# A change to a kernel

A Trainium2 kernel in raw Bass. Each change is traced through the code before it is run; then its result is given, and at the end why.

## The inputs

From the reference program:

~~~python
D_MODEL = 1024
BATCH = 1
SEQ = 256
DEPTH = 2
GRID_W = 64
CTX_LEN = 256
HEAD_DIM = 64
ATTN_HEADS = 8
KV_HEADS = 2
Q_PER_KV = ATTN_HEADS // KV_HEADS
ATTN_WIDTH = ATTN_HEADS * HEAD_DIM
KV_WIDTH = KV_HEADS * HEAD_DIM
WINDOW = 128
BLOCK = 128
FOURIER_GROUPS = 4
FOURIER_GROUP_DIM = 64
FOURIER_WIDTH = FOURIER_GROUPS * FOURIER_GROUP_DIM
CONV_GROUPS = 4
CONV_WIDTH = 256
CONV_TAPS = 3
MIX_WIDTH = ATTN_WIDTH + FOURIER_WIDTH + CONV_WIDTH
PROJ_SIZES = (ATTN_WIDTH, KV_WIDTH, KV_WIDTH, ATTN_WIDTH,
              FOURIER_WIDTH, FOURIER_WIDTH,
              CONV_WIDTH, CONV_WIDTH, CONV_WIDTH, CONV_WIDTH)
PROJ_WIDTH = 2 * ATTN_WIDTH + 2 * KV_WIDTH + 2 * FOURIER_WIDTH + 4 * CONV_WIDTH
ROPE_FREQS = HEAD_DIM // 4
ROPE_BASE = 10000.0
NORM_EPS = 1e-6
N_EVEN = (DEPTH + 1) // 2
N_ODD = DEPTH // 2
N_MOD = 9
D_FF = 2816
EPS = 1e-6
DA_HEADS = 4
DA_HD = 64
DA_VD = 2 * DA_HD
ML_HEADS = 4
ML_QK = 64
ML_V = 128
ML_CONV = 3
GLA_HEADS = 4
GLA_K = 128
CHUNK = 64
def setup_inputs(seed=0):
    out = dict(first_inputs(seed))
    for name, value in second_inputs(seed + 1).items():
        if name != "x":
            out[name + "_2"] = value
    return out
def setup_inputs(seed=0):
    import zlib
    import numpy as np
    out = dict(_drawn_inputs(seed))
    spreads = {}
    factors = {'b_mod': 3.092,
     'sink': 21.561,
     'conv_b': 8.0,
     'mlstm_conv_b_2': 3.831,
     'mlstm_norm_g_2': 3.322}
    for name, (base, spread) in spreads.items():
        noise = np.random.default_rng([zlib.crc32(name.encode()), seed]).standard_normal(out[name].shape)
        drawn = base * np.exp(spread * noise) if base else spread * noise
        out[name] = jnp.asarray(drawn.astype(out[name].dtype))
    for name, factor in factors.items():
        out[name] = (out[name] * factor).astype(out[name].dtype)
    return out
~~~

## The kernel

This version passes the check below. Parts that the changes do not touch are left out, as marked.

~~~python
import math
from contextlib import ExitStack
import numpy as np
import concourse.bass as bass
from concourse import mybir
F32 = mybir.dt.float32
U32 = mybir.dt.uint32
F32R = mybir.dt.float32r
ALU = mybir.AluOpType
ACT = mybir.ActivationFunctionType
AX = mybir.AxisListType
P = 128
D = 1024
KC = D // P
SEQ = 256
CTX = 256
NT = SEQ + CTX
TT = NT // P
DEPTH = 2
# ... lines 20 to 26 left out
FC = D_FF // P
# ... lines 28 to 32 left out
CHUNK = 64
# ... lines 34 to 36 left out
RING = 4
LEAD = 2
FH = FC // 2
SEG = 256
NEG = -1.0e30
def shape_constants():
# ... lines 43 to 49 left out
    for p in range(P):
        axis, half, f = (p % 64) // 32, (p % 32) // 16, p % 16
# ... lines 52 to 75 left out
    same = s // CHUNK == tq // CHUNK
# ... lines 77 to 96 left out
        self.kind, self.rises, self.kw, self.start = kind, rises, kw, {}
    def at(self, name, k=0):
        return self.start.get(name, 0) + k
def gemm_rises(n, per, evac, fed, sumsq):
    r = {"unit_done": n * per, "w_hi": n * per - (0 if fed else LEAD)}
    r["w_ready"] = r["w_hi"]
    for j in range(4):
        r[f"bank_free{j}"] = len(range(j // 2, n, 2)) if evac == "tok" else len(range(j, n, 4))
    if evac == "swiglu":
        r["g_hi_ready"] = r["g_ready"] = n // 2
    if sumsq:
        r["sq_ready"] = r["sq_used"] = n
        r["sums_clear"] = 1
    return r
def plan():
# ... lines 112 to 120 stand in the diff
    def norm(mode, nt, n=0, **kw):
        r = {"ms_sum": 1, "rms_ready": 1, "rstd_ready": 1}
        if mode == "pre":
            r.update({"t_ready": KC, "hi_ready": KC, "h_ready": KC})
        else:
            r["normed"] = KC * (nt // SEQ)
        add("norm", r, mode=mode, nt=nt, n=n, **kw)
    def feed(after=None):
        add("feed", {"w_hi": LEAD, "w_ready": LEAD}, after=after)
# ... lines 130 to 163 stand in the diff
    add("load", {"tokens_T": 8, **{f"bank_free{b}": 1 for b in range(8)}}, which=1)
# ... lines 165 to 179 stand in the diff
            gemm(w, 0, 8, "copy", dst=0)
            gemm(w, 1024, 2, "tok", dst=0)
            gemm(w, 1536, 4, "copy", dst=8)
            gemm(w, 2048, 2, "tok", dst=512)
            gemm(w, 2560, 4, "copy", dst=12, fed=False)
# ... lines 185 to 192 left out
            gemm(("even_w_out_2", 0), 0, 8, "resid", l=l, g=1, sumsq="resid")
        else:
            gemm(w, 0, 4, "copy", tok=(0, SEQ), dst=0)
            gemm(w, 512, 4, "copy", dst=4)
            gemm(w, 1024, 4, "tok", dst=0)
            gemm(w, 2048, 8, "copy", tok=(0, SEQ), dst=8, fed=False)
            add("odd", {"lr_done": 1, "lr_sb": 1, "z_done": 8, "z_sb": 8, "la_ln": 2, "cums": 8,
                        "c_exp": 8, "ckd": 8, "ckd_T": 8, "ckd_sb": 8, "st_done": 8, "st_sb": 8,
                        "x_exp": 8, "x_in": 8, "xkd_T": 8, "xkd_sb": 8, "a_done": 8, "a_sb": 8,
                        "u_done": 24, "u_sb": 24, "o_done": 1, "o_sb": 4, "r_silu": 1, "hsq": 4, "hsum": 4, "hms": 4, "hrms": 4,
# ... lines 203 to 209 stand in the diff
    for p in ph:
        p.start = dict(total)
        for k, v in p.rises.items():
            total[k] = total.get(k, 0) + v
    return ph, total
def build_program(nc, t, const, out):
    phases, total = plan()
    seen = {}
    with ExitStack() as stack:
        def sb(name, shape, dt=F32):
            return stack.enter_context(nc.sbuf_tensor(name, shape, dt))
        sizes = {"resid": KC * NT, "big": 24 * NT, "hT": KC * NT, "mixT": KC * NT, "vtok": TT * D, "stage": STAGE * KC * P,
                 "scr": 2 * RING * KC * P, "modw": 2 * KC * SEG}
# ... lines 223 to 227 left out
        sb("stretch", [P, sum(sizes.values())])
        def over(name, base, at, shape, dt=F32):
            return nc.alloc_sbuf_tensor_at(name, shape, dt, offset=base_of[base] + 4 * at)
        resid = over("resid", "resid", 0, [P, KC, NT])
        big = over("big", "big", 0, [P, 24 * NT])
        big3 = big[:, :].rearrange("p (c n) -> p c n", n=NT)
# ... lines 234 to 238 left out
        modw = over("modw", "modw", 0, [P, 2, KC, SEG])
        h_hi = over("h_hi", "hT", 0, [P, KC, NT], F32R)
        h_lo = over("h_lo", "mixT", 0, [P, KC, NT], F32R)
        g_hi = over("g_hi", "big", 0, [P, 12, NT], F32R)
        g_lo = over("g_lo", "big", 12 * NT, [P, 12, NT], F32R)
        w_hi = over("w_hi", "scr", 0, [P, RING, KC, P], F32R)
        w_lo = over("w_lo", "scr", 4096, [P, RING, KC, P], F32R)
        modb = sb("modb", [P, 2, SEG])
        modr = sb("modr", [P, 2, SEG])
# ... lines 248 to 252 left out
        svec = sb("svec", [P, 2, KC, 32])
        modT = [sb(f"modT{i}", [P, 24 if i < 2 else 72, 2]) for i in range(4)]
        modA = [sb(f"modA{i}", [P, 2 if i < 2 else 6, KC, 2]) for i in range(4)]
# ... lines 256 to 258 left out
        sg = work[:, 2560:3584].rearrange("p (s n) -> p s n", n=NT)
        gt = work[:, 3584:4096]
# ... lines 261 to 272 left out
        ps = stack.enter_context(nc.psum_tensor("ps", [P, 8, BANK], F32))
        sems = {}
        def S(name):
            if name not in sems:
                sems[name] = stack.enter_context(nc.semaphore(name))
            return sems[name]
        def up(ins, name, times=1, by=1):
            seen[name] = seen.get(name, 0) + times * by
            return ins.then_inc(S(name), by)
        def C(name):
            a, n = CONST_COLS[name]
            return cst[:, a:a + n]
        for n in list(total) + ["consts_in", "tokens_in", "zeroed", "eps_set", "dve_chain", "act_chain", "out_written"]:
            S(n)
        w_full = [S(f"w_full{s}") for s in range(STAGE)]
        mod_full = [S(f"mod_full{s}") for s in range(2)]
        ident = C("ident")
        ropeC, ropeS = C("rope")[:, 0:SEQ], C("rope")[:, SEQ:2 * SEQ]
        dftn = C("dftn").rearrange("p (t c n) -> p t c n", t=2, c=2)
        wmask = C("wmask").rearrange("p (t k) -> p t k", t=2)
        mmask = C("mmask").rearrange("p (d t k) -> p d t k", d=2, t=2)
        gmask = C("gmask").rearrange("p (d k) -> p d k", d=2)
        restart = C("restart").rearrange("p (d k) -> p d k", d=2)
        onesPP = ones[:, 0:P]
        xstage = vtok[:, :, :]
# ... lines 298 to 300 left out
        block = stack.enter_context(nc.Block())
        def weight(key):
            w = t[key[0]]
            for i in key[1:]:
                w = w[i]
            return w
        def evacuated(eng, p):
# ... lines 308 to 313 stand in the diff
                full -= 1
            if full > 1:
                with eng.Fori(0, full) as i:
                    yield i, range(step), full
            elif full == 1:
# ... lines 319 to 324 stand in the diff
                x = j * k["per"] + s + LEAD
                if rounds > 1 or k["fed"] or i * k["step"] * k["per"] + x < k["n"] * k["per"]:
                    yield x
        def sp_setup(eng, p):
            loads = 0
# ... lines 330 to 359 left out
                eng.dma_start(wgla[32 * d:32 * d + 16, :], t["gla_w_gate_2"][d]).then_inc(S("consts_in"), 16)
            loads += 2 + 8 + 4
            assert loads == CONST_LOADS
        CONST_LOADS = 33
        def sp_load(eng, p):
# ... lines 365 to 388 stand in the diff
                            eng.wait_ge(S("w_ready"), i * (step * per) + (u - STAGE + 1))
                        rows = slice(k["row0"], k["row0"] + KC)
                        if k["evac"] == "swiglu":
                            col = i * (2 * P) + (k["col0"] + (j // 2) * P + (j % 2) * D_FF)
                        elif k["evac"] == "tok":
                            col = i * (4 * P) + (k["col0"] + (2 * j + s) * P)
                        else:
                            col = i * (4 * P) + (k["col0"] + j * P)
                            first = k["row0"] + sum(ks[:s])
                            rows = slice(first, first + ks[s])
                        eng.dma_start(stage[:, u % STAGE, 0:rows.stop - rows.start, :], w3[:, rows, bass.ds(col, P)]).then_inc(w_full[u % STAGE], 16)
        def sp_store(eng, p):
            for tile in range(2):
                for half in range(2):
                    eng.wait_ge(S("out_sb"), 2 * tile + half + 1)
                    eng.dma_start(out[tile * P:(tile + 1) * P, half * 512:half * 512 + 512],
                                  vtok[:, tile, half * 512:half * 512 + 512]).then_inc(S("out_written"), 16)
            eng.wait_ge(S("out_written"), 64)
        mm, tr = nc.tensor.matmul, nc.tensor.transpose
        def pe_setup(eng, p):
            eng.wait_ge(S("consts_in"), 16 * CONST_LOADS)
            up(tr(ps[:, 0, 0:120], rows1[:, :], ident[0:120, 0:120]), "rows_T")
# ... lines 411 to 417 stand in the diff
                eng.wait_ge(S("normed"), p.at("normed"))
            evacuated(eng, p)
# ... lines 420 to 447 stand in the diff
            if p.at("rms_ready"):
                eng.wait_ge(S("rms_ready"), p.at("rms_ready"))
            up(mm(ps[:, 7, 0:nt], onesPP, sqsum[:, 0:nt], start=True, stop=True), "ms_sum")
        W_X = (("hi", "hi"), ("hi", "lo"), ("lo", "hi"))
        def pe_gemm(eng, p):
            k = p.kw
            a, b = k["tok"]
            ks, u0, per, step, evac = k["ks"], p.at("unit_done"), k["per"], k["step"], k["evac"]
# ... lines 456 to 490 stand in the diff
                for half in range(2):
                    for c in range(4):
                        last = tr(ps[:, 2 * tile + half, c * P:(c + 1) * P], hT[:, half * 4 + c, tile * P:(tile + 1) * P], ident)
                    up(last, "out_T")
# ... lines 495 to 500 left out
        def act_setup(eng, p):
# ... lines 502 to 504 left out
            for blk in range(2):
                up(act(svec[:, blk, :, 0:2], cols1[:, 16 * blk:16 * blk + 16].rearrange("p (v k) -> p k v", v=2), ACT.Silu), "s_ready")
        def act_load(eng, p):
            a = 0 if p.kw["which"] == 0 else SEQ
            for c in range(1, KC, 2):
                eng.wait_ge(S("tokens_T"), p.at("tokens_T", c + 1))
                up(act(resid[:, c, a:NT], ps[:, c, a:NT], ACT.Copy), f"bank_free{c}")
        def act_squares(eng, p):
# ... lines 513 to 515 left out
            if p.kw["after"] == "post" or p.at("normed"):
                eng.wait_ge(S("normed"), p.at("normed") - (KC * (nt // SEQ) if p.kw["after"] == "post" else 0))
            for c in range(KC):
                if p.kw["after"] == "load":
                    eng.wait_ge(S(f"bank_free{c}"), p.at(f"bank_free{c}"))
                else:
                    eng.wait_ge(S("normed"), p.at("normed") + (c + 1 - KC) * (nt // SEQ))
# ... lines 523 to 527 left out
        def act_norm(eng, p):
# ... lines 529 to 533 left out
            if mode == "pre":
                m = 2 * p.kw["block"] + p.kw["l"]
                for c in range(KC):
                    eng.wait_ge(S("t_ready"), p.at("t_ready", c + 1))
                    for v in range(nt // SEQ):
                        sh = modT[m][:, p.kw["n"] * 24 + c, v:v + 1]
                        cols = slice(v * SEQ, (v + 1) * SEQ)
                        last = act(h_hi[:, c, cols], tnorm[:, c % 3, cols], ACT.Identity, bias=sh, scale=1.0)
                    up(last, "hi_ready")
        def act_split(eng, u, i=0, turn=0, rounds=1):
            eng.wait_ge(w_full[u % STAGE], i * (16 * turn // STAGE) + (16 * (u // STAGE) + 16))
            if u >= RING:
                eng.wait_ge(S("unit_done"), i * turn + (u - RING + 1))
            up(act(w_hi[:, u % RING], stage[:, u % STAGE], ACT.Copy), "w_hi", rounds)
        def act_feed(eng, p):
            if p.kw["after"]:
                eng.wait_ge(S(p.kw["after"]), p.at(p.kw["after"]))
            for s in range(LEAD):
                act_split(eng, p.at("unit_done") + s)
# ... lines 553 to 555 left out
        def act_gemm(eng, p):
            k = p.kw
            a, b = k["tok"]
            n = b - a
            u0, per, step, evac = p.at("unit_done"), k["per"], k["step"], k["evac"]
            turn = per * step
            for i, js, rounds in turns(eng, k["n"], step, peel=not k["fed"]):
                for j in js:
                    for x in splits(p, i, j, rounds):
                        act_split(eng, u0 + x, i, turn, rounds)
                    if evac == "swiglu" and j % 2 == 0:
                        eng.wait_ge(S("unit_done"), i * turn + (u0 + j + 1))
                        eng.wait_ge(S(f"bank_free{j + 1}"), p.at(f"bank_free{j + 1}") + i)
                        up(act(sg[:, j // 2, 0:n], ps[:, j, 0:n], ACT.Silu), f"bank_free{j}", rounds)
# ... lines 570 to 576 stand in the diff
                        eng.wait_ge(S(f"bank_free{j}"), p.at(f"bank_free{j}") + i + 1)
                        src = big[:, :] if k["sumsq"] == "big" else resid[:, :, :].rearrange("p c n -> p (c n)")
                        act_square(eng, p, src[:, bass.ds(i * (4 * NT) + j * NT, n)], i, j, rounds)
        def tok_out(j, half):
            return ps[:, 2 * j + half, :].rearrange("p (a n) -> p a n", n=SEQ)
        def tok_dst(k, i, j, half):
            return vtok[:, 2 * half:2 * half + 2, bass.ds(i * (2 * SEQ) + (k["dst"] + j * SEQ), SEQ)]
        def gemm_dst(k, i, j, n):
            return big[:, bass.ds(i * (4 * NT) + (k["dst"] + j) * NT, n)]
# ... lines 586 to 590 left out
        V = nc.vector
# ... lines 592 to 595 left out
        def dve_setup(eng, p):
            for z in (svec[:, :, :, :], wfbd[:, :, :], modb[:, :, :], wgate[:, :, :], gateb[:, :], wlr[:, :, :]):
# ... lines 598 to 600 left out
            for i, (dst, n) in enumerate(((cols1, 120), (cols2, 47))):
                eng.wait_ge(S("rows_T"), i + 1)
                up(V.tensor_copy(dst[:, :], ps[:, i, 0:n]), "rows_sb")
            eng.wait_ge(S("consts_in"), 16 * CONST_LOADS)
            eng.wait_ge(S("rows_sb"), 2)
            link(V.tensor_scalar(nsink[:, :], sinkb[:, :], -1.0, None, ALU.mult))
        def dve_load(eng, p):
            a = 0 if p.kw["which"] == 0 else SEQ
# ... lines 609 to 624 stand in the diff
            evacuated(eng, p)
            def gcol(at):
                return cols1[:, at:at + KC].unsqueeze(2).broadcast_to([P, KC, 2])
            T, A = modT[m], modA[m]
            if blk == 0:
# ... lines 630 to 636 stand in the diff
            eng.wait_ge(S("mod_ready"), p.at("mod_ready", 1))
        def dve_norm(eng, p):
            nt, mode = p.kw["nt"], p.kw["mode"]
            eng.wait_ge(S("rms_ready"), p.at("rms_ready", 1))
            up(V.reciprocal(rstd[:, 0:nt], rms[:, 0:nt]), "rstd_ready")
            eng.wait_ge(S("rstd_ready"), p.at("rstd_ready", 1))
            halves = [slice(v * SEQ, (v + 1) * SEQ) for v in range(nt // SEQ)]
            if mode != "final":
                m = 2 * p.kw["block"] + p.kw["l"]
            def scaled(c):
                if c >= 3:
                    eng.wait_ge(S("h_ready"), p.at("h_ready", c - 2))
                for v, cols in enumerate(halves):
                    last = V.scalar_tensor_tensor(tnorm[:, c % 3, cols], resid[:, c, cols], modA[m][:, 2 * p.kw["n"] if p.kw["block"] else 0, c, v:v + 1],
                                                  rstd[:, cols], ALU.mult, ALU.mult)
                up(last, "t_ready")
            def low_part(c):
                eng.wait_ge(S("hi_ready"), p.at("hi_ready", c + 1))
                for v, cols in enumerate(halves):
                    sh = modT[m][:, p.kw["n"] * 24 + c, v:v + 1]
                    last = V.scalar_tensor_tensor(h_lo[:, c, cols], tnorm[:, c % 3, cols], sh, h_hi[:, c, cols].bitcast(F32), ALU.add, ALU.subtract)
                up(last, "h_ready")
# ... lines 659 to 665 left out
            for c in range(KC):
                for v, cols in enumerate(halves):
                    if mode == "post":
                        y = big3[:, c, cols]
                        link(V.scalar_tensor_tensor(y, y, modA[m][:, 1, c, v:v + 1], rstd[:, cols], ALU.mult, ALU.mult))
                        up(V.tensor_tensor(resid[:, c, cols], resid[:, c, cols], y, ALU.add), "normed")
                    else:
                        up(V.scalar_tensor_tensor(hT[:, c, cols], resid[:, c, cols], cols1[:, FINAL_G + c:FINAL_G + c + 1],
                                                  rstd[:, cols], ALU.mult, ALU.mult), "normed")
            eng.wait_ge(S("normed"), p.at("normed", KC * (nt // SEQ)))
        def dve_split(eng, u, i=0, turn=0, rounds=1):
            eng.wait_ge(S("w_hi"), i * turn + (u + 1))
            up(V.tensor_tensor(w_lo[:, u % RING], stage[:, u % STAGE], w_hi[:, u % RING].bitcast(F32), ALU.subtract), "w_ready", rounds)
        def dve_feed(eng, p):
            for s in range(LEAD):
                dve_split(eng, p.at("unit_done") + s)
        def dve_mixsplit(eng, p):
            for c in range(KC):
                eng.wait_ge(S("hi_ready"), p.at("hi_ready", c + 1))
                x = mixT[:, c, 0:p.kw["nt"]]
                up(V.tensor_tensor(h_lo[:, c, 0:p.kw["nt"]], x, h_hi[:, c, 0:p.kw["nt"]].bitcast(F32), ALU.subtract), "h_ready")
        def dve_gemm(eng, p):
            k = p.kw
            a, b = k["tok"]
# ... lines 690 to 725 stand in the diff
            up(nc.gpsimd.memset(sqsum[:, :], 0.0), "sums_clear")
            eng.wait_ge(S("sums_clear"), p.at("sums_clear", 1))
            for i, js, rounds in turns(eng, items, step):
                for j in js:
                    eng.wait_ge(S("sq_ready"), i * step + (p.at("sq_ready") + j + 1))
                    if p.at("sq_used") + j:
                        eng.wait_ge(S("sq_used"), i * step + (p.at("sq_used") + j))
                    up(nc.gpsimd.tensor_tensor(sqsum[:, 0:n], sqsum[:, 0:n], sq[:, j % 2, 0:n], ALU.add), "sq_used", rounds)
        def pool_squares(eng, p):
            if p.kw["after"] == "load":
                eng.wait_ge(S("tokens_T"), p.at("tokens_T"))
            pool_sums(eng, p, p.kw["nt"], KC, KC)
        def pool_gemm(eng, p):
            if p.kw["sumsq"]:
                eng.wait_ge(S("unit_done"), p.at("unit_done", 1))
                pool_sums(eng, p, p.kw["tok"][1] - p.kw["tok"][0], p.kw["n"], 4)
# ... lines 742 to 865 left out
        def conv3(y, x, w, bias, nt, done=None):
# ... lines 867 to 879 left out
        def dve_mix1(eng, p):
# ... lines 881 to 916 left out
            def gate(pair):
# ... lines 918 to 1259 left out
        def act_odd(eng, p):
# ... lines 1261 to 1276 left out
            for i in range(8):
# ... lines 1278 to 1280 left out
                for c in range(4):
                    cols = slice(c * CHUNK, (c + 1) * CHUNK)
# ... lines 1283 to 1293 left out
        def dve_odd(eng, p):
# ... lines 1295 to 1342 left out
            for h in range(GLA_HEADS):
                eng.wait_ge(S("hrms"), p.at("hrms", h + 1))
                rs = hT[:, 4 + h, 0:SEQ]
                link(V.reciprocal(rs, rs))
                for half in range(2):
                    o = mixT[:, 2 * h + half, 0:SEQ]
                    link(V.scalar_tensor_tensor(o, big3[:, 4 + h, half * SEQ:half * SEQ + SEQ], cols2[:, GLA_G + half:GLA_G + half + 1], rs,
                                                ALU.mult, ALU.mult))
                    last = V.tensor_tensor(o, o, big3[:, 8 + 2 * h + half, 0:SEQ], ALU.mult)
                up(last, "mix_done")
        def run(eng, stages):
            for p in phases:
                if p.kind in stages:
                    stages[p.kind](eng, p)
        @block.gpsimd
        def _(eng):
# ... lines 1359 to 1365 stand in the diff
                      "mix1": pe_mix1, "even": pe_even, "odd": pe_odd, "store": pe_store})
        @block.scalar
        def _(eng):
            run(eng, {"setup": act_setup, "load": act_load, "squares": act_squares, "feed": act_feed, "mixsplit": act_mixsplit, "norm": act_norm, "gemm": act_gemm,
                      "mix1": act_mix1, "even": act_even, "odd": act_odd, "store": act_store})
        @block.vector
        def _(eng):
            run(eng, {"setup": dve_setup, "load": dve_load, "feed": dve_feed, "mixsplit": dve_mixsplit, "mod": dve_mod, "modvec": dve_modvec, "norm": dve_norm,
                      "gemm": dve_gemm, "mix1": dve_mix1, "even": dve_even, "odd": dve_odd, "store": dve_store})
    for name, n in total.items():
        assert seen.get(name, 0) == n, (name, seen.get(name, 0), n)
INPUTS = ["x", "c", "ctx", "c_ctx", "w_mod", "b_mod", "g_pre", "g_post", "w_in", "w_out", "sink", "w_fourier", "conv_w",
          "conv_b", "c_2", "ctx_2", "c_ctx_2", "ada_w_2", "ada_b_2", "norm_g_2", "ffn_w_in_2", "ffn_w_out_2",
# ... lines 1379 to 1381 left out
def dram_views(ap):
    v = dict(ap)
    for n in ("x", "ctx", "ctx_2"):
# ... lines 1385 to 1417 left out
~~~

## The check

Each version is built for the chip and then run in the instruction-level simulator with its race detector on. The run must end, and the outputs must be finite and agree with the reference within bounds. A version can fail by a data race, a semaphore race, a deadlock, NaN or inf, wrong values, a read of memory that it has not written, or a refusal by the build. The simulator fills memory that was never written with NaN and refuses most reads of bytes that still belong to an earlier tile.

## Change 1, to the kernel above

~~~diff
--- before.py
+++ after.py
@@ -112,9 +112,19 @@
     ph = []
     def add(kind, rises, **kw):
         ph.append(Phase(kind, rises, **kw))
-    def gemm(w, col0, n, evac, tok=(0, NT), src="h", ks=(KC,), row0=0, fed=True, sumsq=None, **kw):
+    def gemm(w, col0, n, evac, tok=(0, NT), src="h", ks=(KC,), row0=0, fed=True, sumsq=None, hper=0, **kw):
         per = 2 if evac == "tok" else len(ks)
-        add("gemm", gemm_rises(n, per, evac, fed, sumsq), w=w, col0=col0, n=n, evac=evac, tok=tok, src=src, ks=ks,
+        r = gemm_rises(n, per, evac, fed, sumsq)
+        host = None
+        if hper:
+            host = dict(queue[0])
+            segs = hper * (n // 4)
+            queue[0]["seg0"] += segs
+            if queue[0]["seg0"] == queue[0]["segs"]:
+                queue.pop(0)
+            assert not queue or queue[0]["seg0"] < queue[0]["segs"]
+            r.update({"mod_rows": segs, "mod_cols": segs, "mod_sum0": segs // 2, "mod_sum1": segs // 2, "mod_kept": segs})
+        add("gemm", r, hper=hper, host=host, w=w, col0=col0, n=n, evac=evac, tok=tok, src=src, ks=ks,
             per=per, step=2 if evac == "tok" else 4, row0=row0, fed=fed, sumsq=sumsq, **kw)
     def squares(nt, after):
         add("squares", {"sq_ready": KC, "sq_used": KC, "sums_clear": 1}, nt=nt, after=after)
@@ -130,34 +140,40 @@
     def mixsplit(nt, after):
         feed(after)
         add("mixsplit", {"hi_ready": KC, "h_ready": KC}, nt=nt)
-    def mod(block, l):
-        segs = (3 if block == 0 else 9) * D // SEG
-        add("mod", {"mod_rows": segs, "mod_cols": segs, "bank_free4": segs // 2, "bank_free5": segs // 2,
-                    "bank_free6": segs}, block=block, l=l, segs=segs)
-        add("modvec", {"mod_ready": 1}, block=block, l=l)
+    queue = [dict(block=b, l=l, seg0=0, segs=(3, 9)[b] * D // SEG) for b in range(2) for l in range(DEPTH)]
+    def mod():
+        m = queue.pop(0)
+        segs = m["segs"]
+        add("mod", {"mod_rows": segs, "mod_cols": segs, "mod_sum0": segs // 2, "mod_sum1": segs // 2,
+                    "mod_kept": segs}, host=None, **m)
+    def modvec(block, l, parts=(0,)):
+        add("modvec", {"mod_ready": 1}, block=block, l=l, parts=parts)
     add("setup", {"rows_T": 2, "rows_sb": 2, "s_ready": 2})
     add("load", {"tokens_T": 8, **{f"bank_free{b}": 1 for b in range(8)}}, which=0)
     squares(NT, "load")
     for l in range(DEPTH):
         both = l < DEPTH - 1
         nt = NT if both else SEQ
-        mod(0, l)
-        feed()
+        if l == 0:
+            mod()
+            feed()
+        modvec(0, l)
         norm("pre", NT, block=0, l=l, n=0)
         if both:
             gemm(("w_in", l), 0, 4, "copy", dst=0)
-            gemm(("w_in", l), 512, 18, "copy", dst=4, fed=False)
+            gemm(("w_in", l), 512, 18, "copy", dst=4, fed=False, hper=2)
         else:
             gemm(("w_in", l), 0, 4, "copy", tok=(0, nt), dst=0)
+            add("fetch", {})
             gemm(("w_in", l), 512, 2, "copy", dst=4)
-            gemm(("w_in", l), 768, 16, "copy", tok=(0, nt), dst=6, fed=False)
+            gemm(("w_in", l), 768, 16, "copy", tok=(0, nt), dst=6, fed=False, hper=2)
         na = 16 if both else 8
         add("mix1", {"v_T": 1, "v_sb": 1, "k_swapped": 1, "roped": 1, "gates_done": 1, "scores_ready": 2 * na, "negmax_ready": 2 * na,
                      "probs_raw": 2 * na, "probs_ready": 2 * na, "probsT_done": 2 * na, "probsT_sb": 2 * na,
                      "pv_done": na, "att_gated": na // 2, "dft1": na // 4, "dft1_sb": na // 4, "dft2": 2, "dft2_sb": 2,
                      "dft3": 2, "dft3_gated": 2, "conv_done": 1}, l=l, both=both)
         mixsplit(nt, "att_gated")
-        gemm(("w_out", l), 0, 8, "copy", tok=(0, nt), dst=0, sumsq="big", fed=False)
+        gemm(("w_out", l), 0, 8, "copy", tok=(0, nt), dst=0, sumsq="big", hper=2)
         norm("post", nt, block=0, l=l)
         if both:
             squares(nt, "post")
@@ -165,15 +181,18 @@
     squares(NT, "load")
     for l in range(DEPTH):
         last = l == DEPTH - 1
-        mod(1, l)
-        feed()
-        def ffn(i, nt):
+        modvec(1, l, (0,) if l == 0 else (0, 1, 2))
+        def ffn(i, nt, hpers):
             norm("pre", nt, block=1, l=l, n=2 * i)
             for half in range(2):
-                gemm(("ffn_w_in_2", l, i), half * FH * P, 2 * FH, "swiglu", tok=(0, nt))
+                gemm(("ffn_w_in_2", l, i), half * FH * P, 2 * FH, "swiglu", tok=(0, nt), hper=hpers[2 * half])
                 gemm(("ffn_w_out_2", l, i), 0, KC, "resid", tok=(0, nt), src="g", ks=(6, 5), row0=half * FH, l=l, g=2 * i,
-                     sumsq="resid" if half else None, fed=not (i and half))
-        ffn(0, NT)
+                     sumsq="resid" if half else None, fed=not (last and i and half), hper=hpers[2 * half + 1])
+        if l == 0:
+            ffn(0, NT, (2, 2, 2, 0))
+            modvec(1, 0, (1, 2))
+        else:
+            ffn(0, NT, (0, 0, 0, 0))
         norm("pre", NT, block=1, l=l, n=1)
         w = ("even_w_in_2", 0) if l == 0 else ("odd_w_in_2", 0)
         if l == 0:
@@ -203,7 +222,7 @@
                         "mix_done": 4}, l=l)
             mixsplit(SEQ, "mix_done")
             gemm(("odd_w_out_2", 0), 0, 8, "resid", tok=(0, SEQ), l=l, g=1, sumsq="resid")
-        ffn(1, SEQ if last else NT)
+        ffn(1, SEQ if last else NT, (0, 0, 0, 0) if last else (2, 4, 2, 4))
     norm("final", SEQ)
     add("store", {"out_T": 4, "out_sb": 4})
     total = {}
@@ -308,6 +327,9 @@
             for b in range(8):
                 if p.at(f"bank_free{b}"):
                     eng.wait_ge(S(f"bank_free{b}"), p.at(f"bank_free{b}"))
+            for name in ("mod_sum0", "mod_sum1", "mod_kept"):
+                if p.at(name):
+                    eng.wait_ge(S(name), p.at(name))
         def turns(eng, n, step, peel=False):
             full = n // step
             if peel and n % step == 0:
@@ -319,6 +341,10 @@
                 yield 0, range(step), 1
             if n - full * step:
                 yield full, range(n - full * step), 1
+        def hosted(p, j, js):
+            k = p.kw
+            every = k["step"] // k["hper"] if k["hper"] else 0
+            return j // every if every and len(js) == k["step"] and j % every == 0 else None
         def splits(p, i, j, rounds):
             k = p.kw
             for s in range(k["per"]):
@@ -365,24 +391,36 @@
             if p.kw["which"] == 0:
                 for i, n in enumerate(("x", "ctx")):
                     eng.dma_start(xstage[:, 2 * i:2 * i + 2, :], t[n].rearrange("(a p) d -> p a d", p=P)).then_inc(S("tokens_in"), 16)
-            else:
-                eng.wait_ge(S("normed"), p.at("normed"))
-                eng.dma_start(xstage[:, 2:4, :], t["ctx_2"].rearrange("(a p) d -> p a d", p=P)).then_inc(S("tokens_in"), 16)
-        def sp_mod(eng, p):
-            blk, l, segs = p.kw["block"], p.kw["l"], p.kw["segs"]
+        def sp_segment(eng, p, i, per_turn, x):
+            m = p.kw["host"] or p.kw
+            blk, l = m["block"], m["l"]
             w = (t["w_mod"], t["ada_w_2"])[blk][l].rearrange("(k p) n -> p k n", p=P)
             b = (t["b_mod"], t["ada_b_2"])[blk]
-            with eng.Fori(0, segs // 2) as i:
-                for par in range(2):
-                    eng.wait_ge(S(f"bank_free{4 + par}"), p.at(f"bank_free{4 + par}") + i)
-                    eng.dma_start(modw[:, par], w[:, :, bass.ds(i * (2 * SEG) + par * SEG, SEG)]).then_inc(mod_full[par], 16)
-                    eng.dma_start(modb[0:2, par, :], b[l:l + 1, bass.ds(i * (2 * SEG) + par * SEG, SEG)].broadcast_to([2, SEG])).then_inc(mod_full[par], 16)
+            par = x % 2
+            cols = bass.ds((i * per_turn + (m["seg0"] + x)) * SEG, SEG)
+            before = p.at(f"mod_sum{par}") + x // 2
+            if before:
+                eng.wait_ge(S(f"mod_sum{par}"), i * (per_turn // 2) + before)
+            eng.dma_start(modw[:, par], w[:, :, cols]).then_inc(mod_full[par], 16)
+            eng.dma_start(modb[0:2, par, :], b[l:l + 1, cols].broadcast_to([2, SEG])).then_inc(mod_full[par], 16)
+        def sp_mod(eng, p):
+            with eng.Fori(0, p.kw["segs"] // 2) as i:
+                for x in range(2):
+                    sp_segment(eng, p, i, 2, x)
+        def sp_fetch(eng, p):
+            eng.wait_ge(S("normed"), p.at("normed"))
+            for a in range(2):
+                eng.dma_start(big3[:, 6 + 4 * a:10 + 4 * a, SEQ:NT], t["ctx_2"][a * P:(a + 1) * P, :]
+                              .rearrange("p (c n) -> p c n", n=SEQ)).then_inc(S("tokens_in"), 16)
         def sp_gemm(eng, p):
             k = p.kw
             w, ks, u0, per, step = weight(k["w"]), k["ks"], p.at("unit_done"), k["per"], k["step"]
             w3 = w.rearrange("(k p) n -> p k n", p=P)
             for i, js, _ in turns(eng, k["n"], step):
                 for j in js:
+                    x = hosted(p, j, js)
+                    if x is not None:
+                        sp_segment(eng, p, i, k["hper"], x)
                     for s in range(per):
                         u = u0 + j * per + s
                         if u >= STAGE:
@@ -411,7 +449,7 @@
             up(tr(ps[:, 1, 0:47], rows2[:, :], ident[0:47, 0:47]), "rows_T")
         def pe_load(eng, p):
             which = p.kw["which"]
-            eng.wait_ge(S("tokens_in"), 32 + 16 * which)
+            eng.wait_ge(S("tokens_in"), 32 + 32 * which)
             if which == 0:
                 eng.wait_ge(S("rows_sb"), 2)
             else:
@@ -420,28 +458,39 @@
             for c in range(KC):
                 tiles = range(4) if which == 0 else (2, 3)
                 for a in tiles:
-                    last = tr(ps[:, c, a * P:(a + 1) * P], xstage[:, a, c * P:(c + 1) * P], ident)
+                    if which == 0:
+                        tokens = xstage[:, a, c * P:(c + 1) * P]
+                    else:
+                        tokens = big3[:, 6 + 4 * (a - 2) + c // 2, SEQ + (c % 2) * P:SEQ + (c % 2) * P + P]
+                    last = tr(ps[:, c, a * P:(a + 1) * P], tokens, ident)
                 up(last, "tokens_T")
+        def pe_rows(eng, p, i, per_turn, x, rounds):
+            m = p.kw["host"] or p.kw
+            par = x % 2
+            eng.wait_ge(mod_full[par], i * (16 * per_turn) + (16 * p.at("mod_rows") + 32 * (x // 2) + 32))
+            if p.at(f"mod_sum{par}") + x // 2:
+                eng.wait_ge(S(f"mod_sum{par}"), i * (per_turn // 2) + (p.at(f"mod_sum{par}") + x // 2))
+            for k in range(KC):
+                j = k % 4
+                last = mm(ps[32 * j:32 * j + 32, 4 + par, 0:SEG], svec[:, m["block"], k, :], modw[:, par, k, :], start=k < 4, stop=k >= 4)
+            up(last, "mod_rows", rounds)
+        def pe_cols(eng, p, i, per_turn, x, rounds):
+            par = x % 2
+            eng.wait_ge(S(f"mod_sum{par}"), i * (per_turn // 2) + (p.at(f"mod_sum{par}") + x // 2 + 1))
+            if p.at("mod_kept") + x:
+                eng.wait_ge(S("mod_kept"), i * per_turn + (p.at("mod_kept") + x))
+            for c in range(2):
+                last = mm(ps[:, 6, 2 * c:2 * c + 2], modr[:, par, c * P:(c + 1) * P], C("modsel"), start=True, stop=True)
+            up(last, "mod_cols", rounds)
         def pe_mod(eng, p):
-            blk, segs = p.kw["block"], p.kw["segs"]
-            if p.at("mod_rows") == 0:
-                eng.wait_ge(S("s_ready"), 2)
+            segs = p.kw["segs"]
+            eng.wait_ge(S("s_ready"), 2)
             evacuated(eng, p)
             with eng.Fori(0, segs // 2) as i:
-                for par in range(2):
-                    eng.wait_ge(mod_full[par], i * 32 + (p.at("mod_rows") * 16 + 32))
-                    eng.wait_ge(S(f"bank_free{4 + par}"), p.at(f"bank_free{4 + par}") + i)
-                    for k in range(KC):
-                        j = k % 4
-                        last = mm(ps[32 * j:32 * j + 32, 4 + par, 0:SEG], svec[:, blk, k, :], modw[:, par, k, :],
-                                  start=k < 4, stop=k >= 4)
-                    up(last, "mod_rows", segs // 2)
-                for par in range(2):
-                    eng.wait_ge(S(f"bank_free{4 + par}"), p.at(f"bank_free{4 + par}") + i + 1)
-                    eng.wait_ge(S("bank_free6"), p.at("bank_free6") + 2 * i + par)
-                    for c in range(2):
-                        last = mm(ps[:, 6, 2 * c:2 * c + 2], modr[:, par, c * P:(c + 1) * P], C("modsel"), start=True, stop=True)
-                    up(last, "mod_cols", segs // 2)
+                for x in range(2):
+                    pe_rows(eng, p, i, 2, x, segs // 2)
+                for x in range(2):
+                    pe_cols(eng, p, i, 2, x, segs // 2)
         def pe_norm(eng, p):
             nt = p.kw["nt"]
             eng.wait_ge(S("sq_used"), p.at("sq_used"))
@@ -456,35 +505,66 @@
             w_part = {"hi": w_hi, "lo": w_lo}
             x_part = {"hi": h_hi, "lo": h_lo} if k["src"] == "h" else {"hi": g_hi, "lo": g_lo}
             x_ready, x_chunks = ("h_ready", KC) if k["src"] == "h" else ("g_ready", FH)
+            def weights(i, u):
+                eng.wait_ge(S("w_ready"), i * (step * per) + (u + 1))
+            def operand(x):
+                eng.wait_ge(S(x_ready), p.at(x_ready) - x_chunks + x + 1)
+            def chunk(j, u, c, x):
+                for wp, xp in W_X:
+                    last = mm(ps[:, j, 0:b - a], w_part[wp][:, u % RING, c, :], x_part[xp][:, x, a:b],
+                              start=x == 0 and wp == xp, stop=x == sum(ks) - 1 and wp == "lo")
+                return last
+            def product(i, j, rounds):
+                for s, kc in enumerate(ks):
+                    u = u0 + j * per + s
+                    weights(i, u)
+                    if s == 0:
+                        eng.wait_ge(S(f"bank_free{j}"), p.at(f"bank_free{j}") + i)
+                    for c in range(kc):
+                        x = sum(ks[:s]) + c
+                        if j == 0:
+                            operand(x)
+                        last = chunk(j, u, c, x)
+                    up(last, "unit_done", rounds)
+            def product_pair(i, rounds):
+                for j in range(2):
+                    weights(i, u0 + j)
+                    eng.wait_ge(S(f"bank_free{j}"), p.at(f"bank_free{j}") + i)
+                for x in range(KC):
+                    operand(x)
+                    for j in range(2):
+                        last = chunk(j, u0 + j, x, x)
+                        if x == KC - 1:
+                            up(last, "unit_done", rounds)
+            def token_pair(i, j, rounds):
+                u = u0 + 2 * j
+                weights(i, u)
+                weights(i, u + 1)
+                operand(KC - 1)
+                for tile in range(TT):
+                    bank = 2 * j + tile // 2
+                    if tile % 2 == 0:
+                        eng.wait_ge(S(f"bank_free{bank}"), p.at(f"bank_free{bank}") + i)
+                    for c in range(KC):
+                        for wp, xp in W_X:
+                            last = mm(ps[:, bank, (tile % 2) * SEQ:(tile % 2) * SEQ + SEQ], x_part[xp][:, c, tile * P:(tile + 1) * P],
+                                      w_part[wp][:, u % RING:u % RING + 2, c, :], start=c == 0 and wp == xp, stop=c == KC - 1 and wp == "lo")
+                up(last, "unit_done", rounds, by=2)
             for i, js, rounds in turns(eng, k["n"], step):
+                paired = evac != "tok" and per == 1 and len(js) >= 2
                 for j in js:
-                    for s in range(per):
-                        u = u0 + j * per + s
-                        eng.wait_ge(S("w_ready"), i * (step * per) + (u + 1))
+                    x = hosted(p, j, js)
+                    if x is not None:
+                        pe_rows(eng, p, i, k["hper"], x, rounds)
                     if evac == "tok":
-                        sl = (u - 1) % RING
-                        eng.wait_ge(S("h_ready"), p.at("h_ready"))
-                        for tile in range(TT):
-                            bank = 2 * j + tile // 2
-                            if tile % 2 == 0:
-                                eng.wait_ge(S(f"bank_free{bank}"), p.at(f"bank_free{bank}") + i)
-                            for c in range(KC):
-                                for wp, xp in W_X:
-                                    last = mm(ps[:, bank, (tile % 2) * SEQ:(tile % 2) * SEQ + SEQ], x_part[xp][:, c, tile * P:(tile + 1) * P],
-                                              w_part[wp][:, sl:sl + 2, c, :], start=c == 0 and wp == xp, stop=c == KC - 1 and wp == "lo")
-                        up(last, "unit_done", rounds, by=2)
-                        continue
-                    eng.wait_ge(S(f"bank_free{j}"), p.at(f"bank_free{j}") + i)
-                    for s, kc in enumerate(ks):
-                        u = u0 + j * per + s
-                        for c in range(kc):
-                            x = sum(ks[:s]) + c
-                            if j == 0:
-                                eng.wait_ge(S(x_ready), p.at(x_ready) - x_chunks + x + 1)
-                            for wp, xp in W_X:
-                                last = mm(ps[:, j, 0:b - a], w_part[wp][:, u % RING, c, :], x_part[xp][:, x, a:b],
-                                          start=x == 0 and wp == xp, stop=x == sum(ks) - 1 and wp == "lo")
-                        up(last, "unit_done", rounds)
+                        token_pair(i, j, rounds)
+                    elif paired and j < 2:
+                        if j == 0:
+                            product_pair(i, rounds)
+                    else:
+                        product(i, j, rounds)
+                    if x is not None:
+                        pe_cols(eng, p, i, k["hper"], x, rounds)
         def pe_store(eng, p):
             eng.wait_ge(S("normed"), p.at("normed"))
             for tile in range(2):
@@ -570,7 +650,7 @@
                     elif evac == "tok":
                         eng.wait_ge(S("unit_done"), i * turn + (u0 + 2 * j + 2))
                         up(act(tok_dst(k, i, j, 0), tok_out(j, 0), ACT.Copy), f"bank_free{2 * j}", rounds)
-                    elif evac == "copy" and j % 2:
+                    elif evac == "copy" and j % 2 and not k["sumsq"]:
                         eng.wait_ge(S("unit_done"), i * turn + (u0 + j + 1))
                         up(act(gemm_dst(k, i, j, n), ps[:, j, 0:n], ACT.Copy), f"bank_free{j}", rounds)
                     if k["sumsq"]:
@@ -609,16 +689,22 @@
             for c in range(0, KC, 2):
                 eng.wait_ge(S("tokens_T"), p.at("tokens_T", c + 1))
                 up(V.tensor_copy(resid[:, c, a:NT], ps[:, c, a:NT]), f"bank_free{c}")
+        def dve_rows(eng, p, i, per_turn, x, rounds):
+            par = x % 2
+            eng.wait_ge(S("mod_rows"), i * per_turn + (p.at("mod_rows") + x + 1))
+            up(V.tensor_tensor(modr[:, par, :], ps[:, 4 + par, 0:SEG], modb[:, par, :], ALU.add), f"mod_sum{par}", rounds)
+        def dve_cols(eng, p, i, per_turn, x, rounds):
+            m = p.kw["host"] or p.kw
+            flat = modT[2 * m["block"] + m["l"]][:, :, :].rearrange("p c v -> p (c v)")
+            eng.wait_ge(S("mod_cols"), i * per_turn + (p.at("mod_cols") + x + 1))
+            up(V.tensor_copy(flat[:, bass.ds(i * (4 * per_turn) + 4 * (m["seg0"] + x), 4)], ps[:, 6, 0:4]), "mod_kept", rounds)
         def dve_mod(eng, p):
-            segs, m = p.kw["segs"], 2 * p.kw["block"] + p.kw["l"]
-            flat = modT[m][:, :, :].rearrange("p c v -> p (c v)")
+            segs = p.kw["segs"]
             with eng.Fori(0, segs // 2) as i:
-                for par in range(2):
-                    eng.wait_ge(S("mod_rows"), p.at("mod_rows") + 2 * i + par + 1)
-                    up(V.tensor_tensor(modr[:, par, :], ps[:, 4 + par, 0:SEG], modb[:, par, :], ALU.add), f"bank_free{4 + par}", segs // 2)
-                for par in range(2):
-                    eng.wait_ge(S("mod_cols"), p.at("mod_cols") + 2 * i + par + 1)
-                    up(V.tensor_copy(flat[:, bass.ds(i * 8 + par * 4, 4)], ps[:, 6, 0:4]), "bank_free6", segs // 2)
+                for x in range(2):
+                    dve_rows(eng, p, i, 2, x, segs // 2)
+                for x in range(2):
+                    dve_cols(eng, p, i, 2, x, segs // 2)
         def dve_modvec(eng, p):
             blk, l = p.kw["block"], p.kw["l"]
             m = 2 * blk + l
@@ -630,7 +716,7 @@
                 V.scalar_tensor_tensor(A[:, 0], T[:, 8:16, :], 1.0, gcol(G_PRE + 8 * l), ALU.add, ALU.mult)
                 last = V.tensor_tensor(A[:, 1], T[:, 16:24, :], gcol(G_POST + 8 * l), ALU.mult)
             else:
-                for i in range(3):
+                for i in p.kw["parts"]:
                     V.scalar_tensor_tensor(A[:, 2 * i], T[:, 24 * i + 8:24 * i + 16, :], 1.0, gcol(NORM_G + 24 * l + 8 * i), ALU.add, ALU.mult)
                     last = V.tensor_scalar(A[:, 2 * i + 1], T[:, 24 * i + 16:24 * i + 24, :], 1.0 if i == 1 else 0.5, None, ALU.mult)
             up(last, "mod_ready")
@@ -690,36 +776,43 @@
             n = b - a
             u0, per, step, evac = p.at("unit_done"), k["per"], k["step"], k["evac"]
             turn = per * step
+            def evacuate(i, j, rounds):
+                if evac in ("copy", "swiglu") and not k["sumsq"] and (j % 2) != (evac == "swiglu"):
+                    return
+                eng.wait_ge(S("unit_done"), i * turn + (u0 + j * per + per))
+                if evac == "swiglu":
+                    eng.wait_ge(S(f"bank_free{j - 1}"), p.at(f"bank_free{j - 1}") + i + 1)
+                    eng.wait_ge(S("g_ready"), i * 2 + (p.at("g_ready") + j // 2))
+                    up(V.tensor_tensor(gt[:, 0:n], sg[:, j // 2, 0:n], ps[:, j, 0:n], ALU.mult), f"bank_free{j}", rounds)
+                    cols = bass.ds(i * (2 * NT) + (j // 2) * NT, n)
+                    hi, lo = (g[:, :, :].rearrange("p c n -> p (c n)")[:, cols] for g in (g_hi, g_lo))
+                    eng.wait_ge(S(f"bank_free{j}"), p.at(f"bank_free{j}") + i + 1)
+                    up(V.tensor_copy(hi, gt[:, 0:n]), "g_hi_ready", rounds)
+                    eng.wait_ge(S("g_hi_ready"), i * 2 + (p.at("g_hi_ready") + j // 2 + 1))
+                    up(V.tensor_tensor(lo, gt[:, 0:n], hi.bitcast(F32), ALU.subtract), "g_ready", rounds)
+                elif evac == "resid":
+                    gate = modA[2 + k["l"]][:, :, :, :].rearrange("p s c v -> p (s c v)")
+                    for v in range(n // SEQ):
+                        cols = bass.ds(i * (4 * NT) + j * NT + v * SEQ, SEQ)
+                        rs = resid[:, :, :].rearrange("p c n -> p (c n)")[:, cols]
+                        at = (2 * k["g"] + 1) * KC * 2 + j * 2 + v
+                        last = V.scalar_tensor_tensor(rs, ps[:, j, v * SEQ:(v + 1) * SEQ], gate[:, bass.ds(i * 8 + at, 1)], rs,
+                                                      ALU.mult, ALU.add)
+                    up(last, f"bank_free{j}", rounds)
+                elif evac == "tok":
+                    up(V.tensor_copy(tok_dst(k, i, j, 1), tok_out(j, 1)), f"bank_free{2 * j + 1}", rounds)
+                else:
+                    up(V.tensor_copy(gemm_dst(k, i, j, n), ps[:, j, 0:n]), f"bank_free{j}", rounds)
             for i, js, rounds in turns(eng, k["n"], step, peel=not k["fed"]):
                 for j in js:
+                    seg = hosted(p, j, js)
+                    if seg is not None:
+                        dve_rows(eng, p, i, k["hper"], seg, rounds)
                     for x in splits(p, i, j, rounds):
                         dve_split(eng, u0 + x, i, turn, rounds)
-                    if evac != "resid" and evac != "tok" and (j % 2) != (evac == "swiglu"):
-                        continue
-                    eng.wait_ge(S("unit_done"), i * turn + (u0 + j * per + per))
-                    if evac == "swiglu":
-                        eng.wait_ge(S(f"bank_free{j - 1}"), p.at(f"bank_free{j - 1}") + i + 1)
-                        eng.wait_ge(S("g_ready"), i * 2 + (p.at("g_ready") + j // 2))
-                        up(V.tensor_tensor(gt[:, 0:n], sg[:, j // 2, 0:n], ps[:, j, 0:n], ALU.mult), f"bank_free{j}", rounds)
-                        cols = bass.ds(i * (2 * NT) + (j // 2) * NT, n)
-                        hi, lo = (g[:, :, :].rearrange("p c n -> p (c n)")[:, cols] for g in (g_hi, g_lo))
-                        eng.wait_ge(S(f"bank_free{j}"), p.at(f"bank_free{j}") + i + 1)
-                        up(V.tensor_copy(hi, gt[:, 0:n]), "g_hi_ready", rounds)
-                        eng.wait_ge(S("g_hi_ready"), i * 2 + (p.at("g_hi_ready") + j // 2 + 1))
-                        up(V.tensor_tensor(lo, gt[:, 0:n], hi.bitcast(F32), ALU.subtract), "g_ready", rounds)
-                    elif evac == "resid":
-                        gate = modA[2 + k["l"]][:, :, :, :].rearrange("p s c v -> p (s c v)")
-                        for v in range(n // SEQ):
-                            cols = bass.ds(i * (4 * NT) + j * NT + v * SEQ, SEQ)
-                            rs = resid[:, :, :].rearrange("p c n -> p (c n)")[:, cols]
-                            at = (2 * k["g"] + 1) * KC * 2 + j * 2 + v
-                            last = V.scalar_tensor_tensor(rs, ps[:, j, v * SEQ:(v + 1) * SEQ], gate[:, bass.ds(i * 8 + at, 1)], rs,
-                                                          ALU.mult, ALU.add)
-                        up(last, f"bank_free{j}", rounds)
-                    elif evac == "tok":
-                        up(V.tensor_copy(tok_dst(k, i, j, 1), tok_out(j, 1)), f"bank_free{2 * j + 1}", rounds)
-                    else:
-                        up(V.tensor_copy(gemm_dst(k, i, j, n), ps[:, j, 0:n]), f"bank_free{j}", rounds)
+                    evacuate(i, j, rounds)
+                    if seg is not None:
+                        dve_cols(eng, p, i, k["hper"], seg, rounds)
         def pool_sums(eng, p, n, items, step):
             if p.at("ms_sum"):
                 eng.wait_ge(S("ms_sum"), p.at("ms_sum"))
@@ -1359,7 +1452,7 @@
             run(eng, {"squares": pool_squares, "gemm": pool_gemm})
         @block.sync
         def _(eng):
-            run(eng, {"setup": sp_setup, "load": sp_load, "mod": sp_mod, "gemm": sp_gemm, "store": sp_store})
+            run(eng, {"setup": sp_setup, "load": sp_load, "fetch": sp_fetch, "mod": sp_mod, "gemm": sp_gemm, "store": sp_store})
         @block.tensor
         def _(eng):
             run(eng, {"setup": pe_setup, "load": pe_load, "mod": pe_mod, "norm": pe_norm, "gemm": pe_gemm,
~~~

### Trace

**Step 1: the hunks in order.**
- `plan`: `gemm` gains `hper` and `host`, and a `queue` hands out modulation segments. `mod` now raises `mod_sum0`, `mod_sum1`, `mod_kept` in place of `bank_free4/5/6`. Several `feed()` and `fed=False` move. `modvec` gains `parts`.
- `evacuated` also waits on the three new names. `hosted` maps j to a segment.
- `sp_load` for `which=1` is replaced by `fetch`, which writes `big3` chunks 6 to 13, columns 256 to 511.
- `sp_mod` becomes `sp_segment`, touching `modw[:, par]`, `modb`, `mod_full[par]`.
- `pe_load` reads ctx tokens from `big3`; the `tokens_in` threshold changes.
- `pe_mod` splits into `pe_rows` (banks 4, 5) and `pe_cols` (bank 6).
- `pe_gemm` is restructured with `product_pair` and `token_pair`.
- `act_gemm` and `dve_gemm`: with `sumsq`, all copies go to VectorE. `dve_rows` and `dve_cols` are added.
- A `fetch` entry is added to the sync stages.

**Step 2: segment bookkeeping.** The queue holds (0,0):12, (0,1):12, (1,0):36, (1,1):36. The single `mod()` pops (0,0).
- l=0 `w_in`, n=18, hper=2: 2·4 = 8. `w_out` adds 4, which makes 12, so (0,1) is popped.
- l=1: 16 outputs give 8 and `w_out` gives 4, so (1,0) stands at 12. The FFN with (2,2,2,0) adds 10, 4, 10, which makes 36.
- `ffn(1)` at l=0 with (2,4,2,4) adds 10, 8, 10, 8, which makes 36.

Each segment fills 4 flat columns of `modT`, so 12 segments cover the 24 columns of part 0. `modvec(1, 0, (0,))` needs exactly those 12, and `modvec(1, 0, (1, 2))` comes after segment 35. `hosted` skips short turns through `len(js) == k["step"]`, which agrees with `n // 4`. The counts agree.

**Step 3: feeding.** `w_out` in block 0 is now fed, so its last turns split two units of the next gemm. The matching `feed()` is dropped for l=1 and for both layers of block 1. The final FFN gemm has `fed=not (last and i and half)`, false only at the end. Each gemm therefore receives one lead of two units.

**Step 4: `fetch`.** Is the destination free? In l=1, `w_in` writes chunks 0 to 3 and 6 to 21 only in columns 0 to 255, and chunks 4, 5 in full. `w_out` and the post norm use columns 0 to 255. `fetch` waits `normed` at its start value of 16, after the l=0 post norm. The transfer is `[128, 4, 256]` on both sides, twice. `tokens_in` reaches 32 + 32 = 64, and `32 + 32 * which` asks for 64. The reader's chunk `6 + 4 * (a - 2) + c // 2` and column `SEQ + (c % 2) * P` match the writer. Whether `mix1` uses those columns as scratch is in left-out lines.

**Step 5: the standalone `mod` phase on SP.** This is the first user of the new semaphores, so `p.at("mod_sum0")` and `p.at("mod_sum1")` are 0. Formerly the counter was `bank_free4`, which the first `load` had raised to 1, and the wait was unconditional: `p.at(f"bank_free{4 + par}") + i`. The new code is

`before = p.at(f"mod_sum{par}") + x // 2`
`if before:`
`    eng.wait_ge(S(f"mod_sum{par}"), i * (per_turn // 2) + before)`

`sp_mod` runs `eng.Fori(0, 6)` with x in 0, 1 and `per_turn` 2. Does the guard skip only the first trip? `before` is a Python number fixed when the body is emitted:
- x=0: par=0, `before` = 0 + 0 = 0, so no wait is emitted.
- x=1: par=1, `before` = 0 + 0 = 0, so no wait is emitted.

The loop has one emitted body, and `i` does not enter the condition. The trips are:
- i=0: `modw[:, 0]` gets segment 0 and `modw[:, 1]` segment 1.
- i=1: the threshold should be 1, but no wait exists; segments 2 and 3 go to the same slots.
- i=3: segments 6 and 7, again with no wait.
- i=5: segments 10 and 11, again with no wait.

**Step 6: does something else hold SP back?** `sp_segment` contains only that conditional wait and two `dma_start` calls; `sp_mod` adds only the loop. `mod_full` is waited on by PE, not by SP. The DMA queue supplies no order either: the Trainium skill's DMA page says a later descriptor's completion guarantees that an earlier one has finished reading, not writing, and that ordering comes from waiting on the completion semaphore. So the i=1 write to `modw[:, 0]` is unordered with the i=0 write to the same bytes. It is also unordered with PE's read, `svec[:, m["block"], k, :], modw[:, par, k, :]`, which comes only after `mod_full[0]` reaches 32. The two `modb` writes have the same defect against VectorE's read in `dve_rows`.

**Step 7: the count on `mod_full`.** PE waits `i * 32 + 32`. With later trips in flight, increments from the i=1 DMAs can complete the first 32, so the wait no longer identifies segment 0. This is an ambiguous semaphore wait resulting from the same omission. The two DMAs that share a slot meet earlier than that PE wait, because PE must also pass `s_ready` and `evacuated`.

**Step 8: the same guard in PE.** `pe_rows` skips its `mod_sum` wait for both x in this phase. There, `pe_cols` earlier in PE order has waited `mod_sum{par}` at `i + 1`, so bank 4 and 5 reuse is held. `pe_cols` with x=0 skips `mod_kept`; its wait on `mod_sum0` at `i + 1` follows VectorE's previous `dve_cols` in program order, and that queue is a strict FIFO. This guard is covered; SP's is not.

**Step 9: hosted segments.** There `p.at("mod_sum0")` is at least 6, so `before` is nonzero and the waits are emitted with `i * (per_turn // 2)`. For hper=4, x=2 gives par 0, one more than x=0, and two per turn. These counts hold. `pe_rows` at j=0 of `w_out` writes bank 4 without an `evacuated`; whether `mix1` is still evacuating that bank depends on left-out lines.

**Step 10: product order.** `product_pair` waits both weights and both banks, then takes chunks in turn; banks 0 and 1 are distinct, so their accumulation groups do not share a zero region. `token_pair` uses units u, u+1 with even u relative to the ring, as before. With `sumsq`, VectorE copies every j, matching ScalarE's narrowed condition. No further fault appears.

**Step 11: weighing.** The missing SP wait in the first modulation phase holds on every schedule, since five of the six trips overwrite live slots with nothing ordering them. The first pair met is the two DMAs into `modw[:, 0]`, then DMA against PE's read. The semaphore ambiguity follows from the same place and ranks after. The forecast is a data race on `modw`/`modb`.

Verdict before the run: it fails with a data race (chance of passing: 3 in 100).

### Result

The version failed with a data race.

~~~text
RaceCondition: Single-core race (core 0)
WRITE(modw_56) without proper synchronization with prior op WRITE(modw_56) that updates mod_full0 to 16, but this WRITE only waited on mod_full0 >= 0. Both are SDMA packets (numbered per (queue, engine) ring, over the whole run, in the order their producers registered them): prior is packets on HWDGE queue of SP (qSPDynamicHW) engines 0,1,2,3,4,5,6,7,8,9,10,11,12,13,14,15 (#35 on engine 0); current is packets on HWDGE queue of SP (qSPDynamicHW) engines 0,1,2,3,4,5,6,7,8,9,10,11,12,13,14,15 (#39 on engine 0): same ring (engine 0), but no packet from #35 up to (not including) #39 carries DMB or  [cut]
Prior Instruction I-476 :  SP DMACopy out=[dt.float32@modw_56_set:[[4096, 128], [256, 8], [1, 256]], R64[SP_bcreg0_lo:SP_bcreg0_hi]] in=[dt.float32@in_w_mod_set:R[SP_tmp_474][[3072, 128], [393216, 8], [1, 256]], R64[SP_bcreg0_lo:SP_bcreg0_hi]] queue=qSPDynamicHW mode=Copy oob_is_err=True cce_op=AluOpType.bypass single_packet=False ant_dge_precooked=True  update:S[mod_full0]+=16
Current Instruction I-476 :  SP DMACopy out=[dt.float32@modw_56_set:[[4096, 128], [256, 8], [1, 256]], R64[SP_bcreg0_lo:SP_bcreg0_hi]] in=[dt.float32@in_w_mod_set:R[SP_tmp_474][[3072, 128], [393216, 8], [1, 256]], R64[SP_bcreg0_lo:SP_bcreg0_hi]] queue=qSPDynamicHW mode=Copy oob_is_err=True cce_op=AluOpType.bypass single_packet=False ant_dge_precooked=True  update:S[mod_full0]+=16
~~~

## Trying a fix

Step 5 found it: I-476 is the looped DMA into modw[:, 0]; #35 and #39 are successive trips. "mod_full0 >= 0" reflects the omitted mod_sum0 wait. The message's ring explanation is cut. Step 8's two PE guards share the slip and are mended too.

~~~diff
--- before.py
+++ after.py
@@ -400,6 +400,5 @@
             cols = bass.ds((i * per_turn + (m["seg0"] + x)) * SEG, SEG)
             before = p.at(f"mod_sum{par}") + x // 2
-            if before:
-                eng.wait_ge(S(f"mod_sum{par}"), i * (per_turn // 2) + before)
+            eng.wait_ge(S(f"mod_sum{par}"), i * (per_turn // 2) + before)
             eng.dma_start(modw[:, par], w[:, :, cols]).then_inc(mod_full[par], 16)
             eng.dma_start(modb[0:2, par, :], b[l:l + 1, cols].broadcast_to([2, SEG])).then_inc(mod_full[par], 16)
@@ -469,6 +468,5 @@
             par = x % 2
             eng.wait_ge(mod_full[par], i * (16 * per_turn) + (16 * p.at("mod_rows") + 32 * (x // 2) + 32))
-            if p.at(f"mod_sum{par}") + x // 2:
-                eng.wait_ge(S(f"mod_sum{par}"), i * (per_turn // 2) + (p.at(f"mod_sum{par}") + x // 2))
+            eng.wait_ge(S(f"mod_sum{par}"), i * (per_turn // 2) + (p.at(f"mod_sum{par}") + x // 2))
             for k in range(KC):
                 j = k % 4
@@ -478,6 +476,5 @@
             par = x % 2
             eng.wait_ge(S(f"mod_sum{par}"), i * (per_turn // 2) + (p.at(f"mod_sum{par}") + x // 2 + 1))
-            if p.at("mod_kept") + x:
-                eng.wait_ge(S("mod_kept"), i * per_turn + (p.at("mod_kept") + x))
+            eng.wait_ge(S("mod_kept"), i * per_turn + (p.at("mod_kept") + x))
             for c in range(2):
                 last = mm(ps[:, 6, 2 * c:2 * c + 2], modr[:, par, c * P:(c + 1) * P], C("modsel"), start=True, stop=True)
~~~

On trip i, SP now waits for i sums of each parity, which follow PE's reads of modw and VectorE's reads of modb; mod_full also becomes unambiguous. Trip zero asks for zero and passes. PE's waits match completed sums and copies, so no deadlock follows. No count or space changes. The main remaining risk is a hidden race on banks 4 to 6 between left-out mix1 accesses and the rows hosted by w_out, or scratch overlapping fetch. Chance of passing: 72 in 100.

The patched version passed the check.

The run confirms that the race and anything it hid are gone under the check; the patched version was not run on a chip. The restored SP wait cures the fault and keeps hosting and prefetching. It gives up no intended overlap, since a slot's `modb` part cannot be refilled before the sum that reads it. The two PE waits were never tested alone, and step 8 shows their order was already implied, so this run does not prove them needed.

## Why change 1 failed

The deciding rule is on the Trainium skill's DMA page: the queue alone does not order the writes of two DMAs on it, so the second is to be issued after a wait that shows the first one complete; SP had no such wait here, and the message agrees.

The kernel before change 1 waited unconditionally on `bank_free4` and `bank_free5`, already 1 after `load`, at `p.at(...) + i`. Each refill of a slot therefore followed VectorE's sum, which followed PE's matmuls and so the earlier DMAs.

A chip could be harmed: segments can overwrite weights still being loaded or read (not run).

The trace in hindsight. Steps 5 and 6 decided it and hold. The recounts hold too: 12, 12, 36 and 36 segments, and five overwriting trips of six.

The count ambiguity of step 7 was not reported; the patched version lacks it, since SP's restored wait orders the trips. The `modb` race is likewise likely but unreported, and the same wait closes it.

Step 8 rested the `mod_kept` guard on VectorE's queue order. The patched version makes that wait explicit, so its run does not settle whether the guard alone would have done.

Steps 4 and 9 left `mix1` open on left-out lines. The patched version changes neither place and passed, so the check found no fault there, though the printed lines do not show what orders them.

To carry over. When a wait inside an emitted loop is put behind a Python condition, evaluate the condition with the phase's start counts: if it ignores the loop variable, a zero start removes the wait from every trip. That is a fault where no other wait gives the order, as on SP here. Check this especially when a semaphore that started at 1 is replaced by one that starts at 0.
